# A change to a kernel

A Trainium2 kernel in raw Bass. Each change is traced through the code before it is run; then its result is given, and at the end why.

## The inputs

From the reference program:

~~~python
D_MODEL = 2048
BATCH = 1
SEQ = 256
DEPTH = 2
N_MIXERS = 4
WIDTH = D_MODEL
EPS = 1e-6
CONV_WIDTH = 31
HG_HEAD_DIM = 128
HG_HEADS = WIDTH // HG_HEAD_DIM
HG_CHUNK = 64
DA_HEAD_DIM = 128
DA_HEADS = WIDTH // (2 * DA_HEAD_DIM)
DA_V_DIM = 2 * DA_HEAD_DIM
ROPE_THETA = 500000.0
ROPE_DIM = DA_HEAD_DIM // 4
Q_BLOCK = 128
FN_GROUPS = 8
FN_GROUP_DIM = WIDTH // FN_GROUPS
N_CONV = len(range(0, DEPTH, N_MIXERS))
N_HGRN = len(range(1, DEPTH, N_MIXERS))
N_DIFF = len(range(2, DEPTH, N_MIXERS))
N_FNET = len(range(3, DEPTH, N_MIXERS))
DEPTH_2 = 1
NUM_MIXERS = 2
ATT_HEAD_DIM = 64
ATT_Q_HEADS = D_MODEL // ATT_HEAD_DIM
ATT_KV_HEADS = ATT_Q_HEADS // 8
ATT_GROUP = ATT_Q_HEADS // ATT_KV_HEADS
WINDOW = 128
ATT_BLOCK = WINDOW
ROPE_THETA_2 = 10000.0
QKV_WIDTH = (ATT_Q_HEADS + 2 * ATT_KV_HEADS) * ATT_HEAD_DIM
SSM_D_INNER = 2 * D_MODEL
SSM_HEAD_DIM = 64
SSM_HEADS = SSM_D_INNER // SSM_HEAD_DIM
SSM_GROUPS = 8
SSM_HEADS_PER_GROUP = SSM_HEADS // SSM_GROUPS
def setup_inputs(seed=0):
    out = dict(first_inputs(seed))
    for name, value in second_inputs(seed + 1).items():
        if name != "x":
            out[name + "_2"] = value
    return out
def setup_inputs(seed=0):
    import zlib
    import numpy as np
    out = dict(_drawn_inputs(seed))
    spreads = {}
    factors = {'conv_norm': 3.629,
     'conv_dw_b': 2.884,
     'conv_ln_g': 4.503,
     'conv_ln_b': 5.29,
     'hgrn_o_norm': 5.939,
     'mixer_norm_2': 8.0,
     'ffn_norm_2': 6.002,
     'attn_q_norm_2': 8.0,
     'attn_k_norm_2': 8.0,
     'attn_sinks_2': 41.104}
    for name, (base, spread) in spreads.items():
        noise = np.random.default_rng([zlib.crc32(name.encode()), seed]).standard_normal(out[name].shape)
        drawn = base * np.exp(spread * noise) if base else spread * noise
        out[name] = jnp.asarray(drawn.astype(out[name].dtype))
    for name, factor in factors.items():
        out[name] = (out[name] * factor).astype(out[name].dtype)
    return out
~~~

## The kernel

This version passes the check below. Parts that the changes do not touch are left out, as marked.

~~~python
from contextlib import ExitStack
import numpy as np
import concourse.bass as bass
from concourse import mybir
F32 = mybir.dt.float32
F32R = mybir.dt.float32r
I32 = mybir.dt.int32
ACT = mybir.ActivationFunctionType
ALU = mybir.AluOpType
AX = mybir.AxisListType
P = 128
D = 2048
S = 256
TB = S // P
KT = D // P
GC = 512
CK = 2
CPG = KT // CK
SLOTS = 4
EPS = 1e-6
# ... lines 21 to 25 left out
HPG = GC // P
HD = 64
QH = D // HD
KVH = QH // 8
D_FF = 5632
FKT = D_FF // P
FJ = D_FF // GC
FCH = FKT // CK
# ... lines 34 to 39 stand in the diff
    def __init__(self, iters, per_iter, chunk0, pair0, uses0, chunks=CPG, lead=0):
        self.chunk0, self.pair0, self.uses0 = chunk0, pair0, uses0
        assert iters == 1 or per_iter % 2 == 0
        self.uses_per = [sum(self.pair(k) == p for k in range(per_iter)) for p in range(2)]
        head = [(k, c) for cs in (range(chunks - 4), (chunks - 4, chunks - 3), (chunks - 2, chunks - 1))
                for k in range(lead) for c in cs]
        self.seq = head + [(k, c) for k in range(lead, per_iter) for c in range(chunks)]
        self.last = {k: i for i, (k, c) in enumerate(self.seq) if c == chunks - 1}
        self.chunks = chunks
        self.chunk1 = chunk0 + iters * len(self.seq)
# ... lines 50 to 52 left out
    def base(self, j):
        return self.chunk0 + j * len(self.seq)
    def done(self, j, k):
        return self.base(j) + self.last[k] + 1
    def use(self, j, k):
        return self.uses0[self.pair(k)] + j * self.uses_per[self.pair(k)] + k // 2
    def end(self, k):
        return self.last[k] + 1
# ... lines 61 to 70 left out
def is_first(j):
    return isinstance(j, int) and j == 0
class Hooks(dict):
    def put(self, tick, step):
        self.setdefault(tick, []).append(step)
        return self
    def later(self, ticks):
        return Hooks({t - ticks: steps for t, steps in self.items() if t >= ticks})
    def with_(self, other):
        for t, steps in other.items():
            self.setdefault(t, []).extend(steps)
        return self
def build(nc, t, out):
    ph = phases()
    ctx = ExitStack()
    with ctx:
        def sb(stack, name, shape, dt=F32):
            return stack.enter_context(nc.sbuf_tensor(name, shape, dt))
        def sem(name):
            return ctx.enter_context(nc.semaphore(name))
        raw = sb(ctx, "raw", [P, SLOTS, CK, GC])
        w_hi = sb(ctx, "w_hi", [P, SLOTS, CK, GC], F32R)
        w_lo = sb(ctx, "w_lo", [P, SLOTS, CK, GC], F32R)
        x = sb(ctx, "x", [P, TB, D])
        h_hi = sb(ctx, "h_hi", [P, KT, S], F32R)
        h_lo = sb(ctx, "h_lo", [P, KT, S], F32R)
# ... lines 97 to 108 stand in the diff
        lmask = sb(mix, "lmask", [P, len(LEVELS), P], I32)
        wmask = sb(mix, "wmask", [P, 3 * P])
        inv_freq = sb(mix, "inv_freq", [P, HD // 2])
        onorm = sb(mix, "onorm", [P, P])
        qkn = sb(mix, "qkn", [P, 2, HD])
# ... lines 114 to 119 stand in the diff
        y_lo = sb(conv_s, "y_lo", [P, KT, S], F32R)
        vpad = sb(conv_s, "vpad", [P, KT, VP])
        cy = sb(conv_s, "cy", [P, KT, S])
        szt = sb(conv_s, "szt", [P, KT, S])
        atok = sb(conv_s, "atok", [P, TB, GC])
        sg = sb(conv_s, "sg", [P, TB, GC])
        xT = szt
        ln_std = sb(conv_s, "ln_std", [P, S])
# ... lines 128 to 131 left out
        qtok = sb(hs, "qtok", [P, TB, GC])
        aftok = sb(hs, "aftok", [P, TB, GC])
        abtok = sb(hs, "abtok", [P, TB, GC])
        vtok = sb(hs, "vtok", [P, TB, GC])
        sz = sb(hs, "sz", [P, TB, GC])
        qT = sb(hs, "qT", [P, HPG, S])
        kf = sb(hs, "kf", [P, HPG, S])
        kb = sb(hs, "kb", [P, HPG, S])
        Bc = sb(hs, "Bc", [P, HPG, S])
        Xc = sb(hs, "Xc", [P, HPG, S])
        E = sb(hs, "E", [P, 2, 2, HPG, S])
        ST = sb(hs, "ST", [P, 2, HPG, 2, P])
# ... lines 144 to 163 left out
        mix.close()
        f_hi = sb(ctx, "f_hi", [P, FKT, S], F32R)
        f_lo = sb(ctx, "f_lo", [P, FKT, S], F32R)
        acc = ctx.enter_context(nc.psum_tensor("acc", [P, 2, TB, GC], F32))
        T = ctx.enter_context(nc.psum_tensor("T", [P, 4, 512], F32))
        T01 = T[:, 0:2, :]
        T23 = T[:, 2:4, :]
        raw_in = [sem(f"raw_in{s}") for s in range(SLOTS)]
        hi_ready, split_ready, chunk_used = sem("hi_ready"), sem("split_ready"), sem("chunk_used")
        pair_free = [sem("pair_free0"), sem("pair_free1")]
        small_in, table_in, x_in = sem("small_in"), sem("table_in"), [sem(f"x_in{k}") for k in range(4)]
        const_ready, feat_in, xT_in = sem("const_ready"), sem("feat_in"), [sem(f"xT_in{k}") for k in range(4)]
        lb_diff, lb_ready = sem("lb_diff"), sem("lb_ready")
        x_done = sem("x_done")
        n_sq, n_ms, n_std, n_rstd, n_T, n_hi, n_lo = (sem(f"norm_{s}") for s in ("sq", "ms", "std", "rstd", "T", "hi", "lo"))
# ... lines 179 to 186 stand in the diff
            sem(f"att_{s}") for s in ("cs", "ang", "ev", "sq", "ss", "std", "rope", "T", "cp"))
        a_s, a_sm, a_m, a_p, a_sink, a_pt, a_ptc, a_o, a_y, a_yT, a_hi, a_lo = (
            sem(f"att_{s}") for s in ("s", "sm", "m", "p", "sink", "pt", "ptc", "o", "y", "yT", "yhi", "ylo"))
        f_g, f_y, f_T, f_h, f_l = (sem(f"ffn_{s}") for s in ("g", "y", "T", "hi", "lo"))
        out_ready, out_done = sem("out_ready"), sem("out_done")
        def rounded(ap):
            return ap.bitcast(F32)
        def flat(ap):
            return ap.rearrange("p a b -> p (a b)")
        def group_columns(k):
            return slice(k * GC, (k + 1) * GC)
        def slots(base, i):
            return base + i, i % SLOTS, base * (16 // SLOTS) + 16 * (i // SLOTS + 1)
        block = ctx.enter_context(nc.Block())
        @block.sync
        def _(sp):
# ... lines 203 to 207 left out
            def stream(name, j, source, hooks=None):
                base = ph[name].base(j)
                for i, (k, c) in enumerate(ph[name].seq):
                    for f in (hooks or {}).get(i, ()):
                        f()
                    n, slot, _ = slots(base, i)
                    W, col = source(k)
                    if not (isinstance(n, int) and n < SLOTS):
                        sp.wait_ge(split_ready, n - SLOTS + 1)
                    sp.dma_start(raw[:, slot, :, :], W[c * CK * P:(c + 1) * CK * P, bass.ds(col, GC)]
                                 .rearrange("(k p) n -> p k n", p=P)).then_inc(raw_in[slot], 16)
            W = t["conv_w_in"][0]
            def ab(j):
                at = Hooks()
                if is_first(j):
                    for k in range(4):
                        at.put(k, lambda k=k: turned_in(k)).put(4 + k, lambda k=k: x_rows_in(k))
                stream("conv_ab", j, lambda k: (W, k * D + j * GC), at)
# ... lines 226 to 228 left out
            stream("conv_z", 0, lambda k: (W, 2 * D + k * GC))
            stream("conv_out", 0, lambda k: (t["conv_w_out"][0], k * GC))
            with sp.Fori(0, 4) as j:
                stream("hgrn", j, lambda k: (t["hgrn_w_in"][0], k * D + j * GC))
            stream("hgrn_z", 0, lambda k: (t["hgrn_w_in"][0], 4 * D + k * GC))
            stream("hgrn_out", 0, lambda k: (t["hgrn_w_out"][0], k * GC))
            stream("kv_q", 0, lambda k: (t["attn_w_qkv_2"][0], (k - 1) * GC if k else D))
            stream("att_out", 0, lambda k: (t["attn_w_o_2"][0], k * GC))
            with sp.Fori(0, FJ) as j:
                stream("gate_up", j, lambda k: (t[("ffn_w_gate_2", "ffn_w_up_2")[k]][0], j * GC))
            stream("down", 0, lambda k: (t["ffn_w_down_2"][0], k * GC))
            for k in range(4):
                sp.wait_ge(out_ready, k + 1)
                sp.dma_start(out.rearrange("a (b p) d -> p (a b) d", p=P)[:, :, group_columns(k)],
                             x[:, :, group_columns(k)]).then_inc(out_done, 16)
# ... lines 244 to 257 stand in the diff
                                        ALU.subtract).then_inc(split_ready, 1)
                if n >= 16 and n % 16 == 3 and n < 80:
                    v_out(n // 16 - 1)
        @block.tensor
        def _(pe):
            def transposes(dst, src, done):
                for q in range(4):
                    for tb in range(TB):
                        at = (q % 2) * S + tb * P
                        last = nc.tensor.transpose(dst[:, q // 2, at:at + P], src[:, tb, q * P:(q + 1) * P], ident[:, :])
                last.then_inc(done, 1)
            def stream(name, j, hi, lo, hooks=None, need=None):
                p = ph[name]
                base = p.base(j)
                for i, (k, c) in enumerate(p.seq):
                    n, slot, _ = slots(base, i)
                    if need is not None and k == 0:
                        need(c)
                    if c == 0 and not (isinstance(p.use(j, k), int) and p.use(j, k) == 0):
                        pe.wait_ge(pair_free[p.pair(k)], 2 * p.use(j, k))
                    pe.wait_ge(split_ready, n + 1)
                    for kk in range(CK):
                        for tb in range(TB):
                            kt = c * CK + kk
                            o, a = acc[:, p.pair(k), tb, :], slice(tb * P, (tb + 1) * P)
                            nc.tensor.matmul(o, hi[:, kt, a], w_hi[:, slot, kk, :], start=kt == 0, stop=False)
                            nc.tensor.matmul(o, hi[:, kt, a], w_lo[:, slot, kk, :], start=False, stop=False)
                            last = nc.tensor.matmul(o, lo[:, kt, a], w_hi[:, slot, kk, :], start=False,
                                                    stop=kt == p.chunks * CK - 1)
                    last.then_inc(chunk_used, 1)
                    for f in (hooks or {}).get(i, ()):
                        f()
# ... lines 290 to 327 left out
            def mean():
                for half in range(2):
                    pe.wait_ge(c_tap, 3 * GROUP_TAPS + (half + 1) * HALF_TAPS)
                    for kt in (range(14), range(14, KT))[half]:
                        last = nc.tensor.matmul(T[:, 2, 0:S], ones[:, :], cy[:, kt, :], start=kt == 0, stop=kt == KT - 1)
                last.then_inc(c_mean, 1)
            def variance():
                for q in range(4):
                    pe.wait_ge(c_sq, q + 1)
                    for i in range(4):
                        last = nc.tensor.matmul(T[:, 3, 0:S], ones[:, :],
                                                (atok, sg)[q % 2].rearrange("p a (b c) -> p (a b) c", c=S)[:, i, :],
                                                start=q == 0 and i == 0, stop=q == 3 and i == 3)
                    last.then_inc(c_var, 1)
            at = Hooks().put(5, lambda: v_turn(3))
            for k in range(3):
                at.put(8 * k + 12, lambda k=k: z_turn(k))
            stream("conv_z", 0, h_hi, h_lo, at)
            z_turn(3)
            mean()
            variance()
            stream("conv_out", 0, y_hi, y_lo, x_turns("conv_out", 1, (c_zc, 8)), lambda c: pe.wait_ge(c_lo, c // 2 + 1))
# ... lines 350 to 371 stand in the diff
                for h in range(HPG):
                    v = lambda s: vtok[:, s, h * P:(h + 1) * P]
                    for tb in range(TB):
                        o = T[:, tb, h * P:(h + 1) * P]
                        nc.tensor.matmul(o, ST[:, 1, h, tb, :], v(tb), start=True, stop=False)
# ... lines 377 to 385 stand in the diff
                    stream("hgrn", j, h_hi, h_lo, x_turns("conv_out", 1, None).later(32), normed(1))
                else:
                    stream("hgrn", j, h_hi, h_lo, process(j - 1))
            qaai(0)
            qaai(1)
# ... lines 391 to 403 left out
            def k_turn():
                pe.wait_ge(a_rp, 1)
                for h in range(KVH):
                    for tb in range(TB):
                        last = nc.tensor.transpose(T[:, h // 2, (h % 2) * S + tb * P:(h % 2) * S + tb * P + P],
                                                   kdup[:, tb, h, :, :].rearrange("p a b -> p (a b)"), ident[:, :])
                last.then_inc(a_T, 1)
# ... lines 411 to 427 left out
            def turn_p(g, i):
                for h in (2 * i, 2 * i + 1):
# ... lines 430 to 434 left out
                    for b in range(3):
                        last = nc.tensor.transpose(T[:, h % 2, b * P:(b + 1) * P], sm[:, h, b * P:(b + 1) * P], ident[:, :])
                    last.then_inc(a_pt, 1)
# ... lines 438 to 479 left out
        def _(act):
            A = nc.scalar.activation
# ... lines 482 to 493 left out
            def stream(name, j, hooks=None):
                base = ph[name].base(j)
                for i in range(len(ph[name].seq)):
                    n, slot, loads = slots(base, i)
                    act.wait_ge(raw_in[slot], loads)
                    if not (isinstance(n, int) and n < SLOTS):
                        act.wait_ge(chunk_used, n - SLOTS + 1)
                    A(w_hi[:, slot, :, :], raw[:, slot, :, :], ACT.Copy).then_inc(hi_ready, 1)
                    for f in (hooks or {}).get(i, ()):
                        f()
            def evacuate(name, j, k, norm, dst, func=ACT.Copy, done=None):
                act.wait_ge(n_rstd, norm + 1)
                act.wait_ge(chunk_used, ph[name].done(j, k))
                for tb in range(TB):
                    A(dst[:, tb, :], acc[:, ph[name].pair(k), tb, :], func, scale=rs[:, norm, tb:tb + 1]).then_inc(pair_free[ph[name].pair(k)], 1)
                nc.scalar.drain().then_inc(done, 1)
            def x_hi(s, k):
# ... lines 511 to 514 left out
                for q in range(4):
                    kt = 4 * k + q
                    src = xT[:, kt, :] if s == 0 else T[:, q // 2, (q % 2) * S:(q % 2 + 1) * S]
                    last = A(h_hi[:, kt, :], src, ACT.Copy, scale=feat[:, kt, R_NORM0 + s:R_NORM0 + s + 1])
                last.then_inc(n_hi, 1)
            def x_squares(s, k):
# ... lines 521 to 525 left out
                for tb in range(TB):
                    last = A(fg[:, tb, :], x[:, tb, group_columns(k)], ACT.Square, accum_out=ssq[:, tb, k:k + 1])
                last.then_inc(n_sq, 1)
            def x_std(s):
                act.wait_ge(n_ms, s + 1)
                A(rms[:, 1, :], rms[:, 0, :], ACT.Sqrt, scale=1.0 / D, bias=eps[:, 0:1]).then_inc(n_std, 1)
# ... lines 532 to 538 left out
            def bounds_out():
                act.wait_ge(lb_diff, 2)
                for d in range(2):
                    A(lbt[:, d, 1, :], lbt[:, d, 0, :], ACT.Sigmoid, scale=-1.0)
                    A(lbt[:, d, 0, :], lbt[:, d, 0, :], ACT.Sigmoid).then_inc(lb_ready, 1)
            def pad_copy(j):
                act.wait_ge(c_T, j + 1)
                for b in range(2):
                    A(vpad[:, bass.ds(4 * j + 2 * b, 2), PAD:PAD + S], T[:, b, :].rearrange("p (a b) -> p a b", a=2),
                      ACT.Copy).then_inc(c_pad, 1)
            def v_steps(j):
                return Hooks().put(2, lambda: b_out(j)).put(6, lambda: pad_copy(j))
            def a_out(j):
                if not is_first(j):
                    act.wait_ge(c_T, j)
                evacuate("conv_ab", j, 0, 0, atok, ACT.Copy, c_a)
            def b_out(j):
                evacuate("conv_ab", j, 1, 0, sg, ACT.Sigmoid, c_sg)
            def ab(j):
                at = Hooks()
                if is_first(j):
# ... lines 560 to 566 stand in the diff
            ab(0)
            ab(1)
            with act.Fori(2, 4) as j:
                ab(j)
            def z_out(k):
                if k:
                    act.wait_ge(c_zT, k)
                evacuate("conv_z", 0, k, 0, sg, ACT.Silu, c_z)
            def z_copy(k):
                act.wait_ge(c_zT, k + 1)
                for b in range(2):
                    A(szt[:, 4 * k + 2 * b:4 * k + 2 * b + 2, :].rearrange("p a b -> p (a b)"), T[:, b, :],
                      ACT.Copy).then_inc(c_zc, 1)
# ... lines 580 to 583 left out
            def layer_norm():
                z_out(3)
                z_copy(3)
                for q in range(4):
# ... lines 588 to 590 left out
                    A(flat((atok, sg)[q % 2]), flat(cy[:, 4 * q:4 * q + 4, :]), ACT.Square).then_inc(c_sq, 1)
                act.wait_ge(c_var, 4)
                A(ln_std[:, :], T[:, 3, 0:S], ACT.Sqrt, bias=eps[:, 0:1]).then_inc(c_std, 1)
# ... lines 594 to 596 left out
            def ln_act(q):
                act.wait_ge(c_n, q + 1)
                for kt in range(4 * q, 4 * q + 4):
                    last = A(cy[:, kt, :], cy[:, kt, :], ACT.Silu, scale=feat[:, kt, R_LNG:R_LNG + 1], bias=feat[:, kt, R_LNB:R_LNB + 1])
                last.then_inc(c_act, 1)
            def ln_hi(q):
                act.wait_ge(c_g, q + 1)
                A(y_hi[:, 4 * q:4 * q + 4, :], cy[:, 4 * q:4 * q + 4, :], ACT.Copy).then_inc(c_hi, 1)
            at = Hooks().put(3, layer_norm).put(4, lambda: ln_hi(1)).put(4, lambda: ln_act(2)).put(5, lambda: ln_hi(2))
            at.put(5, lambda: ln_act(3)).put(6, lambda: ln_hi(3))
            stream("conv_out", 0, at.with_(x_norm("conv_out", 1)))
            def raw_out(j, k, dst):
                if not is_first(j):
                    if k < 3:
                        act.wait_ge(g_T, 3 * (j - 1) + k + 1)
                    else:
                        act.wait_ge(g_av, j)
                evacuate("hgrn", j, k, 1, dst, ACT.Copy, g_raw)
            def q_copy(j):
                act.wait_ge(g_T, 3 * j + 1)
                if not is_first(j):
                    act.wait_ge(g_mm, 9 * j)
                A(flat(qT[:, :, :]), flat(T01), ACT.Copy).then_inc(g_act, 1)
            def gates(j, d):
                act.wait_ge(g_T, 3 * j + 2 + d)
                if not is_first(j):
                    act.wait_ge(g_on, j)
                s = Bc[:, :, :] if d == 0 else E[:, 1, 0, :, :]
# ... lines 625 to 643 stand in the diff
                A(flat(E[:, 1, 1, :, :]), flat(T01), ACT.Square).then_inc(g_o, 1)
            def o_std(j):
# ... lines 646 to 657 stand in the diff
                for k, dst in enumerate((qtok, aftok, abtok)):
                    at.put(8 * k + 10, lambda k=k, dst=dst: raw_out(j, k, dst))
                stream("hgrn", j, at)
            qaai(0)
            qaai(1)
            with act.Fori(2, 4) as j:
# ... lines 664 to 668 left out
            def hz_hi(k):
                act.wait_ge(g_yT, k + 1)
                for b in range(2):
                    A(flat(y_hi[:, 4 * k + 2 * b:4 * k + 2 * b + 2, :]), T[:, 2 + b, :], ACT.Copy).then_inc(g_hi, 1)
            at = Hooks().put(0, lambda: raw_out(3, 3, vtok)).with_(process(3))
# ... lines 674 to 676 left out
            def sines():
                act.wait_ge(a_ang, 1)
                A(cs[:, 0, :, :].rearrange("p a b -> p (a b)"), ang[:, 0, :, :].rearrange("p a b -> p (a b)"), ACT.Sin)
                A(cs[:, 1, :, :].rearrange("p a b -> p (a b)"), ang[:, 1, :, :].rearrange("p a b -> p (a b)"), ACT.Sin).then_inc(a_cs, 1)
            stream("hgrn_out", 0, at.later(32).with_(x_norm("hgrn_out", 2)).put(16, sines))
            def q_out(g):
# ... lines 683 to 687 left out
                A(asq[:, :, 0:w], src[:, :, 0:w], ACT.Square).then_inc(a_sq, 1)
            def q_std(g):
                act.wait_ge(a_ss, g + 2)
                w = 2 * KVH if g < 0 else 16
                A(ast[:, 1, 0:w], ast[:, 0, 0:w], ACT.Sqrt, scale=1.0 / HD, bias=eps[:, 0:1]).then_inc(a_std, 1)
            def qk_copy(g):
                act.wait_ge(a_T, g + 2)
                dst = kT if g < 0 else aqT
                for b in range(2):
                    A(flat(dst[:, 2 * b:2 * b + 2, :]), T[:, b, :], ACT.Copy).then_inc(a_cp, 1)
# ... lines 698 to 706 left out
            def p_copy(g, i):
                for h in (2 * i, 2 * i + 1):
# ... lines 709 to 711 left out
                    A(PT[:, h % 2, :], T[:, h % 2, 0:3 * P], ACT.Copy).then_inc(a_ptc, 1)
            def y_out_hi(g):
                act.wait_ge(a_yT, g + 1)
                for b in range(2):
                    A(flat(y_hi[:, 4 * g + 2 * b:4 * g + 2 * b + 2, :]), T[:, 2 + b, :], ACT.Copy).then_inc(a_hi, 1)
# ... lines 717 to 739 left out
            def f_hi_out(j):
                act.wait_ge(f_T, j + 1)
                for b in range(2):
                    A(f_hi[:, bass.ds(4 * j + 2 * b, 2), :], T[:, b, :].rearrange("p (a b) -> p a b", a=2),
                      ACT.Copy).then_inc(f_h, 1)
# ... lines 745 to 753 left out
        def _(dve):
            V = nc.vector
            TT = nc.vector.tensor_tensor
            STT = nc.vector.scalar_tensor_tensor
            def settle():
                return nc.vector.drain()
            def stream(name, j, hooks=None):
                base = ph[name].base(j)
                for i in range(len(ph[name].seq)):
                    n, slot, _ = slots(base, i)
                    dve.wait_ge(hi_ready, n + 1)
                    TT(w_lo[:, slot, :, :], raw[:, slot, :, :], rounded(w_hi[:, slot, :, :]), ALU.subtract).then_inc(split_ready, 1)
                    for f in (hooks or {}).get(i, ()):
                        f()
            def low(dst, src, hi, done):
                TT(dst, src, rounded(hi), ALU.subtract).then_inc(done, 1)
            def x_lo(s, k):
                dve.wait_ge(n_hi, 4 * s + k + 1)
                for q in range(4):
                    kt = 4 * k + q
                    src = xT[:, kt, :] if s == 0 else T[:, q // 2, (q % 2) * S:(q % 2 + 1) * S]
                    last = STT(out=h_lo[:, kt, :], in0=src,
                               scalar=feat[:, kt, R_NORM0 + s:R_NORM0 + s + 1], in1=rounded(h_hi[:, kt, :]),
                               op0=ALU.mult, op1=ALU.subtract)
                last.then_inc(n_lo, 1)
            def residual(name, k):
                dve.wait_ge(chunk_used, ph[name].done(0, k))
                for tb in range(TB):
                    TT(x[:, tb, group_columns(k)], acc[:, ph[name].pair(k), tb, :], x[:, tb, group_columns(k)],
                       ALU.add).then_inc(pair_free[ph[name].pair(k)], 1)
                settle().then_inc(out_ready if name == "down" else x_done, 1)
            def x_sums(s):
                dve.wait_ge(n_sq, 4 * (s + 1))
                V.tensor_reduce(rms[:, 0, :], ssq[:, :, :], AX.X, ALU.add).then_inc(n_ms, 1)
            def x_rstd(s):
                dve.wait_ge(n_std, s + 1)
                V.reciprocal(rs[:, s, :], rms[:, 1, :]).then_inc(n_rstd, 1)
            def x_norm(name, s):
                at = Hooks()
                for k in range(4):
                    e = ph[name].end(k)
                    at.put(e + 2, lambda k=k: residual(name, k)).put(e + 5, lambda k=k: x_lo(s, k))
                return at.put(ph[name].end(3) + 4, lambda: x_sums(s)).put(ph[name].end(3) + 6, lambda: x_rstd(s))
            def taps(j):
                for i in range(GROUP_TAPS):
                    half, tap, q = i // HALF_TAPS, i % HALF_TAPS // 2, i % 2
                    kt = bass.ds(4 * j + 2 * half + q, 1)
                    v = flat(vpad[:, kt, tap:tap + S])
                    w = flat(feat[:, kt, tap:tap + 1])
                    y = T[:, 2 + half, q * S:(q + 1) * S]
                    if i == 0:
                        dve.wait_ge(c_pad, 2 * (j + 1))
                    if tap == 0:
                        V.tensor_scalar(y, v, w, flat(feat[:, kt, R_DWB:R_DWB + 1]), ALU.mult, ALU.add).then_inc(c_tap, 1)
                        continue
                    dve.wait_ge(c_tap, j * GROUP_TAPS + i - 1)
                    STT(out=flat(cy[:, kt, :]) if tap == TAPS - 1 else y, in0=v, scalar=w, in1=y, op0=ALU.mult,
                        op1=ALU.add).then_inc(c_tap, 1)
            def bounds_in():
# ... lines 813 to 823 stand in the diff
                return cy[:, 4 * q:4 * q + 4, :]
            def layer_norm():
                settle()
                dve.wait_ge(c_mean, 1)
                for q in range(4):
                    TT(block_of(q), block_of(q), T[:, 2, 0:S].unsqueeze(1).to_broadcast([P, 4, S]), ALU.subtract).then_inc(c_d, 1)
                dve.wait_ge(c_std, 1)
                V.reciprocal(ln_rstd[:, :], ln_std[:, :])
                settle()
                for q in range(4):
                    TT(block_of(q), block_of(q), ln_rstd[:, :].unsqueeze(1).to_broadcast([P, 4, S]), ALU.mult).then_inc(c_n, 1)
# ... lines 835 to 838 left out
            def ln_gate(q):
                dve.wait_ge(c_zc, 8)
                dve.wait_ge(c_act, q + 1)
                TT(block_of(q), block_of(q), szt[:, 4 * q:4 * q + 4, :], ALU.mult).then_inc(c_g, 1)
            def ln_lo(q):
                dve.wait_ge(c_hi, q + 1)
                low(y_lo[:, 4 * q:4 * q + 4, :], block_of(q), y_hi[:, 4 * q:4 * q + 4, :], c_lo)
            at = Hooks().put(3, layer_norm).put(4, lambda: ln_lo(1)).put(4, lambda: ln_gate(2)).put(5, lambda: ln_lo(2))
            at.put(5, lambda: ln_gate(3)).put(6, lambda: ln_lo(3))
# ... lines 848 to 874 stand in the diff
            def bounds(c):
                n = HPG * S // (2 * c)
# ... lines 877 to 919 stand in the diff
                V.tensor_reduce(ssh[:, 0, :], E[:, 1, 1, :, :].rearrange("p a (b c) -> p (a b) c", c=P), AX.X, ALU.add).then_inc(g_ss, 1)
            def o_scale(j):
                dve.wait_ge(g_std, j + 1)
                V.reciprocal(ssh[:, 2, :], ssh[:, 1, :])
                settle()
                e = E[:, 1, 0, :, :].rearrange("p a (b c) -> p (a b) c", c=P)
                TT(e, e, ssh[:, 2, :].unsqueeze(2).to_broadcast([P, 8, P]), ALU.mult)
                settle()
# ... lines 928 to 940 stand in the diff
                stream("hgrn", j, x_norm("conv_out", 1).later(32) if is_first(j) else process(j - 1))
            qaai(0)
            qaai(1)
            with dve.Fori(2, 4) as j:
                qaai(j)
            def gate(k):
                dve.wait_ge(g_on, k + 1)
                dve.wait_ge(g_z, k + 1)
                TT(sz[:, :, :], sz[:, :, :], o_all[:, k, :, :], ALU.mult).then_inc(g_y, 1)
            def z_lo(k):
                for b in range(2):
                    dve.wait_ge(g_hi, 2 * k + b + 1)
                    kk = slice(4 * k + 2 * b, 4 * k + 2 * b + 2)
                    low(flat(hy_lo[:, kk, :]), T[:, 2 + b, :], flat(y_hi[:, kk, :]), g_lo)
# ... lines 955 to 958 left out
            def angles():
                V.tensor_copy(posf[:, :], posi[:, :])
                settle()
# ... lines 962 to 987 left out
                settle().then_inc(a_ang, 1)
# ... lines 989 to 997 left out
            def sums(g):
                dve.wait_ge(a_sq, g + 2)
                nh = KVH if g < 0 else 8
                V.tensor_reduce(ast[:, 0, 0:TB * nh].rearrange("p (a b) -> p a b", a=TB),
                                asq[:, :, 0:nh * HD].rearrange("p a (b c) -> p a b c", c=HD), AX.X, ALU.add).then_inc(a_ss, 1)
            def rope(g):
# ... lines 1004 to 1029 left out
                settle().then_inc(a_rp, 1)
            def masked(g, half):
                for h in range(4 * half, 4 * half + 4):
# ... lines 1033 to 1035 left out
                    STT(out=sm[:, h, :], in0=T[:, h % 4, 0:3 * P], scalar=HD ** -0.5, in1=wmask[:, :],
                        op0=ALU.mult, op1=ALU.add).then_inc(a_sm, 1)
            def maxima(g):
# ... lines 1039 to 1050 left out
                settle().then_inc(a_m, 1)
            def finish(g):
# ... lines 1053 to 1060 left out
                TT(ay[:, :, :].rearrange("p a (b c) -> p (a b) c", c=HD), T23.rearrange("p a (b c) -> p (a b) c", c=HD),
                   ast[:, 6, :].unsqueeze(2).to_broadcast([P, 16, HD]), ALU.mult).then_inc(a_y, 1)
# ... lines 1063 to 1078 left out
            def u_out(j):
                dve.wait_ge(f_g, j + 1)
                dve.wait_ge(chunk_used, ph["gate_up"].done(j, 1))
                for tb in range(TB):
                    STT(out=fg[:, tb, :], in0=acc[:, ph["gate_up"].pair(1), tb, :], scalar=rs[:, 3, tb:tb + 1], in1=fg[:, tb, :],
                        op0=ALU.mult, op1=ALU.mult).then_inc(pair_free[ph["gate_up"].pair(1)], 1)
                settle().then_inc(f_y, 1)
# ... lines 1086 to 1134 left out
~~~

## The check

Each version is built for the chip and then run in the instruction-level simulator with its race detector on. The run must end, and the outputs must be finite and agree with the reference within bounds. A version can fail by a data race, a semaphore race, a deadlock, NaN or inf, wrong values, a read of memory that it has not written, or a refusal by the build. The simulator fills memory that was never written with NaN and refuses most reads of bytes that still belong to an earlier tile. The race detector takes semaphore waits and drains, with what follows from them, as order. Queue order serves between TensorE's matmuls and transposes, except in the row-tile case below; on another engine it does not order a compute instruction's write after an earlier compute instruction's read, whatever the distance. It also counts as data races, when nothing orders them, two engines on one PSUM bank and 32-partition quadrant, reads included; two matmuls from different row tiles of one tiling mode into one bank and quadrant; and two Pool instructions in which different Q7 cores both read or both write the same 16 partitions, the cores being counted from each operand's start partition. A wait on an engine's compute instruction covers its earlier compute instructions. Most reads of SBUF or PSUM bytes last written under another tensor's name are refused, padding included.

## Change 1, to the kernel above

~~~diff
--- before.py
+++ after.py
@@ -34,6 +34,8 @@
 LEVELS = [64, 32, 16, 8, 4, 2, 1]
 TWO_PI = 2 * np.pi
 LN_MIN = 2.0 ** -64
+FIRST_LOWS = 2 * CPG
+ACT_TAKES = 4
 (R_DWB, R_LNG, R_LNB, R_NORM0, R_NORM1, R_NORM2, R_NORM3, R_F0, R_F1, R_B0, R_B1) = range(TAPS, TAPS + 11)
 ROWS = TAPS + 11
 class Phase:
@@ -97,12 +99,12 @@
         fg = sb(ctx, "fg", [P, TB, GC])
         ident = sb(ctx, "ident", [P, P])
         feat = sb(ctx, "feat", [P, KT, ROWS])
-        eps = sb(ctx, "eps", [P, 1])
+        eps = sb(ctx, "eps", [P, 2])
         ssq = sb(ctx, "ssq", [P, TB, 4])
         rms = sb(ctx, "rms", [P, 2, TB])
         rs = sb(ctx, "rs", [P, 4, TB])
         none = sb(ctx, "none", [P, 2])
-        sb(ctx, "align_turned", [P, 24])
+        sb(ctx, "align_turned", [P, 56])
         mix = ExitStack()
         y_hi = sb(mix, "y_hi", [P, KT, S], F32R)
         ones = sb(mix, "ones", [P, P])
@@ -114,6 +116,7 @@
         sinks = sb(mix, "sinks", [P, QH])
         posi = sb(mix, "posi", [P, TB], I32)
         lbt = sb(mix, "lbt", [P, 2, 2, KT])
+        lbj = sb(mix, "lbj", [P, 2, 2, HPG])
         cs = sb(mix, "cs", [P, 2, TB, HD // 2])
         sb(mix, "align_low", [P, 24])
         conv_s = ExitStack()
@@ -179,8 +182,8 @@
         c_a, c_sg, c_v, c_T, c_pad, c_tap = (sem(f"conv_{s}") for s in ("a", "sg", "v", "T", "pad", "tap"))
         c_z, c_zT, c_zc, c_mean, c_d, c_sq, c_var, c_std, c_n, c_act, c_g, c_hi, c_lo = (
             sem(f"ln_{s}") for s in ("z", "zT", "zc", "mean", "d", "sq", "var", "std", "n", "act", "g", "hi", "lo"))
-        g_raw, g_T, g_act, g_aff, g_D, g_E, g_G, g_mm, g_S = (
-            sem(f"hgrn_{s}") for s in ("raw", "T", "act", "aff", "D", "E", "G", "mm", "S"))
+        g_raw, g_T, g_act, g_lb, g_D, g_E, g_G, g_mm, g_S = (
+            sem(f"hgrn_{s}") for s in ("raw", "T", "act", "lb", "D", "E", "G", "mm", "S"))
         g_av, g_o, g_ss, g_std, g_on, g_z, g_y, g_yT, g_hi, g_lo = (
             sem(f"hgrn_{s}") for s in ("av", "o", "ss", "std", "on", "z", "y", "yT", "yhi", "ylo"))
         a_cs, a_ang, a_ev, a_sq, a_ss, a_std, a_rp, a_T, a_cp = (
@@ -244,14 +247,16 @@
             sp.wait_ge(out_done, 64)
         @block.gpsimd
         def _(pool):
-            nc.gpsimd.memset(eps[:, :], EPS).then_inc(const_ready, 1)
+            nc.gpsimd.memset(eps[:, 0:1], EPS).then_inc(const_ready, 1)
+            nc.gpsimd.memset(eps[:, 1:2], LN_MIN).then_inc(const_ready, 1)
             nc.gpsimd.memset(ones[:, :], 1.0 / D).then_inc(const_ready, 1)
             nc.gpsimd.memset(vpad[:, :, :], 0.0).then_inc(const_ready, 1)
             def v_out(j):
                 pool.wait_ge(c_a, j + 1)
                 pool.wait_ge(c_sg, j + 1)
                 nc.gpsimd.tensor_tensor(atok[:, :, :], atok[:, :, :], sg[:, :, :], ALU.mult).then_inc(c_v, 1)
-            for n in range(ph["conv_out"].chunk0):
+            pool.wait_ge(split_ready, FIRST_LOWS)
+            for n in range(FIRST_LOWS, ph["conv_out"].chunk0):
                 pool.wait_ge(hi_ready, n + 1)
                 slot = n % SLOTS
                 nc.gpsimd.tensor_tensor(w_lo[:, slot, :, :], raw[:, slot, :, :], rounded(w_hi[:, slot, :, :]),
@@ -350,22 +355,22 @@
             def turn(j, i, src):
                 pe.wait_ge(g_raw, 4 * j + i + 1)
                 if i == 2:
-                    pe.wait_ge(g_act, 5 * j + 1)
+                    pe.wait_ge(g_act, 7 * j + 1)
                 elif i == 0 and not is_first(j):
                     pe.wait_ge(g_o, 2 * j)
                 transposes(T23 if i == 1 else T01, src, g_T)
-            def level(j, l):
-                pe.wait_ge(g_G, 9 * j + l + 1)
-                if l:
-                    pe.wait_ge(g_S, 9 * j + l)
-                e = E[:, l % 2, :, :, :]
+            def level(j, s):
+                pe.wait_ge(g_G, 9 * j + s + 1)
+                if s:
+                    pe.wait_ge(g_S, 9 * j + s)
+                e = E[:, (s + 1) % 2, :, :, :]
                 for h in range(HPG):
                     for b in range(2):
                         o = T[:, h // 2, (h % 2) * S + b * P:(h % 2) * S + b * P + P]
                         sl = slice(b * P, (b + 1) * P)
-                        tl = slice((1 - b) * P, (2 - b) * P) if l == 0 else sl
-                        q = qT[:, h, tl] if l == 1 else e[:, 1, h, tl]
-                        last = nc.tensor.matmul(o, e[:, 0, h, sl], q, start=True, stop=True)
+                        tl = slice((1 - b) * P, (2 - b) * P) if s == 1 else sl
+                        g, q = (e[:, 1, h, sl], qT[:, h, tl]) if s == 0 else (e[:, 0, h, sl], e[:, 1, h, tl])
+                        last = nc.tensor.matmul(o, g, q, start=True, stop=True)
                 last.then_inc(g_mm, 1)
             def av(j):
                 pe.wait_ge(g_S, 9 * j + 9)
@@ -377,9 +382,10 @@
                         last = nc.tensor.matmul(o, ST[:, 0, h, 1 - tb, :], v(1 - tb), start=False, stop=True)
                 last.then_inc(g_av, 1)
             def process(j):
-                at = Hooks().put(0, lambda: turn(j, 0, qtok)).put(1, lambda: turn(j, 1, aftok)).put(3, lambda: turn(j, 2, abtok))
-                for l in range(9):
-                    at.put(10 + 2 * l, lambda l=l: level(j, l))
+                at = Hooks().put(0, lambda: turn(j, 0, qtok)).put(1, lambda: turn(j, 1, aftok)).put(2, lambda: turn(j, 2, abtok))
+                at.put(7, lambda: level(j, 0))
+                for s in range(1, 9):
+                    at.put(10 + 2 * s, lambda s=s: level(j, s))
                 return at.put(28, lambda: av(j))
             def qaai(j):
                 if is_first(j):
@@ -560,7 +566,7 @@
                     for k in range(4):
                         at.put(k, lambda k=k: x_hi(0, k)).put(6 + k // 2, lambda k=k: x_squares(0, k))
                     at.put(8, lambda: x_std(0)).put(9, tables).put(12, bounds_out)
-                    act.wait_ge(const_ready, 3)
+                    act.wait_ge(const_ready, 4)
                 else:
                     at = v_steps(j - 1)
                 stream("conv_ab", j, at.put(10, lambda: a_out(j)))
@@ -625,19 +631,36 @@
                 a = (T23, T01)[d]
                 A(flat(s), flat(a), ACT.Sigmoid)
                 A(flat((kf, kb)[d][:, :, :]), flat(a), ACT.Sigmoid, scale=-1.0).then_inc(g_act, 1)
-            def ln(j, d):
-                act.wait_ge(g_aff, 2 * j + d + 1)
+            def ln_f(j, d):
+                act.wait_ge(g_lb, j + 1)
+                act.wait_ge(g_act, 7 * j + 3)
                 s = Bc[:, :, :] if d == 0 else E[:, 1, 0, :, :]
-                A(flat(s), flat(s), ACT.Ln).then_inc(g_act, 1)
-            def exp(j, l):
-                act.wait_ge(g_D, 8 * j + max(l, 1))
-                e = E[:, l % 2, :, :, :].rearrange("p a b c -> p (a b c)")
+                for h in range(HPG):
+                    last = A(s[:, h, :], s[:, h, :], ACT.Ln, scale=lbj[:, d, 1, h:h + 1], bias=lbj[:, d, 0, h:h + 1])
+                last.then_inc(g_act, 1)
+            def ln_k(j, d):
+                act.wait_ge(g_G, 9 * j + 1)
+                k = (kf, kb)[d]
+                for h in range(HPG):
+                    last = A(k[:, h, :], k[:, h, :], ACT.Ln, scale=lbj[:, d, 1, h:h + 1], bias=eps[:, 1:2])
+                last.then_inc(g_act, 1)
+            def exp(j, s):
+                act.wait_ge(g_D, 8 * j + s)
+                e = E[:, (s + 1) % 2, :, :, :].rearrange("p a b c -> p (a b c)")
                 A(e, e, ACT.Exp).then_inc(g_E, 1)
-            def take(j, l):
-                act.wait_ge(g_mm, 9 * j + l + 1)
-                if l == 0 and not is_first(j):
+            def take(j, s):
+                act.wait_ge(g_mm, 9 * j + s + 1)
+                if s == 0 and not is_first(j):
                     act.wait_ge(g_av, j)
-                A(ST[:, l, :, :, :].rearrange("p a b c -> p (a b c)"), flat(T01), ACT.Copy).then_inc(g_S, 1)
+                if s < 2:
+                    A(ST[:, 1 - s, :, :, :].rearrange("p a b c -> p (a b c)"), flat(T01), ACT.Copy).then_inc(g_S, 1)
+                    return
+                c = LEVELS[s - 2]
+                for i in range(P // c):
+                    r, o = slice(i * c, (i + 1) * c), (i ^ 1) * c
+                    last = A(ST[r, 1, :, :, o:o + c].rearrange("p a b c -> p (a b) c"),
+                             flat(T01[r, :, :]).rearrange("p (a c) -> p a c", c=P)[:, :, o:o + c], ACT.Copy)
+                last.then_inc(g_S, 1)
             def o_out(j):
                 act.wait_ge(g_av, j + 1)
                 A(flat(E[:, 1, 0, :, :]), flat(T01), ACT.Copy).then_inc(g_o, 1)
@@ -646,12 +669,14 @@
                 act.wait_ge(g_ss, j + 1)
                 A(ssh[:, 1, :], ssh[:, 0, :], ACT.Sqrt, scale=1.0 / P, bias=eps[:, 0:1]).then_inc(g_std, 1)
             def process(j):
-                at = Hooks().put(3, lambda: q_copy(j)).put(4, lambda: gates(j, 0)).put(6, lambda: gates(j, 1))
-                at.put(6, lambda: ln(j, 0)).put(8, lambda: ln(j, 1)).put(10, lambda: exp(j, 0))
-                for l in range(2):
-                    at.put(13 + 2 * l, lambda l=l: take(j, l))
-                for l in range(2, 9):
-                    at.put(11 + 2 * l, lambda l=l: exp(j, l))
+                at = Hooks().put(3, lambda: q_copy(j)).put(4, lambda: gates(j, 0)).put(5, lambda: gates(j, 1))
+                for d in range(2):
+                    at.put(6 + d, lambda d=d: ln_f(j, d)).put(8 + d, lambda d=d: ln_k(j, d))
+                at.put(10, lambda: take(j, 0))
+                for s in range(1, 9):
+                    at.put(11 + 2 * s, lambda s=s: exp(j, s))
+                    if s < ACT_TAKES:
+                        at.put(13 + 2 * s, lambda s=s: take(j, s))
                 return at.put(30, lambda: o_out(j)).put(31, lambda: o_std(j))
             def qaai(j):
                 at = x_norm("conv_out", 1).later(32) if is_first(j) else Hooks().put(0, lambda: raw_out(j - 1, 3, vtok)).with_(process(j - 1))
@@ -813,11 +838,11 @@
                 for d, (r0, r1) in enumerate(((R_F0, R_F1), (R_B0, R_B1))):
                     TT(lbt[:, d, 0, :], feat[:, :, r1], feat[:, :, r0], ALU.subtract).then_inc(lb_diff, 1)
             dve.wait_ge(feat_in, 16)
+            at = Hooks()
             for k in range(4):
-                x_lo(0, k)
-            x_sums(0)
-            x_rstd(0)
-            bounds_in()
+                at.put(k, lambda k=k: x_lo(0, k))
+            at.put(7, lambda: x_sums(0)).put(8, lambda: x_rstd(0)).put(9, bounds_in)
+            stream("conv_ab", 0, at)
             with dve.Fori(0, 4) as j:
                 taps(j)
             def block_of(q):
@@ -848,27 +873,40 @@
             dve.wait_ge(split_ready, ph["conv_out"].chunk0)
             stream("conv_out", 0, at.with_(x_norm("conv_out", 1)))
             dve.wait_ge(lb_ready, 2)
+            V.tensor_scalar(lbt[:, :, 0, :], lbt[:, :, 0, :], LN_MIN, None, ALU.max)
+            settle()
             dve.wait_ge(table_in, 16 * 8)
-            def affine(j, d):
-                dve.wait_ge(g_act, 5 * j + (2, 3)[d])
-                k = (kf, kb)[d]
-                s = Bc if d == 0 else E[:, 1, 0, :, :]
+            def bounds_of(j):
+                if not is_first(j):
+                    dve.wait_ge(g_act, 7 * j)
+                V.tensor_copy(lbj[:, :, :, :], lbt[:, :, :, bass.ds(4 * j, 4)]).then_inc(g_lb, 1)
+            def diagonal(j):
+                dve.wait_ge(g_act, 7 * j + 3)
                 for h in range(HPG):
-                    lb = lbt[:, d, 0, bass.ds(4 * j + h, 1)]
-                    ob = lbt[:, d, 1, bass.ds(4 * j + h, 1)]
-                    V.tensor_scalar(s[:, h, :], s[:, h, :], ob, lb, ALU.mult, ALU.add)
-                    V.tensor_scalar(k[:, h, :], k[:, h, :], ob, None, ALU.mult)
-                settle()
-                s = s[:, :, :].rearrange("p a b -> p (a b)")
-                V.tensor_scalar(s, s, LN_MIN, None, ALU.max).then_inc(g_aff, 1)
-            def scans(j):
-                dve.wait_ge(g_act, 5 * j + 5)
+                    V.tensor_scalar(E[:, 1, 1, h, :], kf[:, h, :], lbj[:, 0, 1, h:h + 1], None, ALU.mult)
+                settle()
+                for h in range(HPG):
+                    last = STT(out=E[:, 1, 1, h, :], in0=kb[:, h, :], scalar=lbj[:, 1, 1, h:h + 1],
+                               in1=E[:, 1, 1, h, :], op0=ALU.mult, op1=ALU.add)
+                last.then_inc(g_G, 1)
+            def scan_f(j):
+                dve.wait_ge(g_act, 7 * j + 4)
+                for h in range(HPG):
+                    V.tensor_tensor_scan(Bc[:, h, :], Bc[:, h, :], Bc[:, h, :], 0.0, ALU.add, ALU.bypass)
+            def scan_b(j):
+                dve.wait_ge(g_act, 7 * j + 5)
                 lf = E[:, 1, 0, :, :]
                 for h in range(HPG):
-                    V.tensor_tensor_scan(Bc[:, h, :], Bc[:, h, :], Bc[:, h, :], 0.0, ALU.add, ALU.bypass)
                     V.tensor_tensor_scan(Xc[:, h, 1:S], lf[:, h, 0:S - 1], lf[:, h, 0:S - 1], 0.0, ALU.add, ALU.bypass)
                 V.memset(Xc[:, :, 0:1], 0.0)
                 settle()
+            def keys(j, d):
+                dve.wait_ge(g_act, 7 * j + 6 + d)
+                if d == 0:
+                    TT(kf[:, :, :], kf[:, :, :], Bc[:, :, :], ALU.subtract)
+                else:
+                    TT(kb[:, :, :], kb[:, :, :], Xc[:, :, :], ALU.add)
+                    settle()
             def halves(a, c):
                 v = a.rearrange("p h (b two c) -> p (h b) two c", two=2, c=c)
                 return v[:, :, 0, :], v[:, :, 1, :]
@@ -877,43 +915,33 @@
                 f = halves(Bc[:, :, :], c)[0][:, :, c - 1:c]
                 b = halves(Xc[:, :, :], c)[1][:, :, 0:1]
                 return f.to_broadcast([P, n, c]), b.to_broadcast([P, n, c])
-            def width(l):
-                return P if l == 0 else LEVELS[l - 2]
-            def diffs(j, l):
-                e = E[:, l % 2, :, :, :]
-                if l >= 2:
-                    dve.wait_ge(g_mm, 9 * j + l - 1)
-                if l == 1:
-                    TT(e[:, 0, :, :], kf[:, :, :], kb[:, :, :], ALU.add)
-                    return
-                c = width(l)
+            def width(s):
+                return P if s == 1 else LEVELS[s - 2]
+            def diffs(j, s):
+                e = E[:, (s + 1) % 2, :, :, :]
+                if s >= 2:
+                    dve.wait_ge(g_mm, 9 * j + s - 1)
+                c = width(s)
                 rf, rb = bounds(c)
-                fl, fr = halves(Bc[:, :, :], c)
-                bl, br = halves(Xc[:, :, :], c)
+                fr, bl = halves(Bc[:, :, :], c)[1], halves(Xc[:, :, :], c)[0]
+                kl, kr = halves(kf[:, :, :], c)[0], halves(kb[:, :, :], c)[1]
                 gl, gr = halves(e[:, 0, :, :], c)
                 ql, qr = halves(e[:, 1, :, :], c)
-                TT(gl, rf, fl, ALU.subtract)
-                TT(gr, br, rb, ALU.subtract)
+                TT(gl, rf, kl, ALU.add)
+                TT(gr, kr, rb, ALU.subtract)
                 TT(ql, rb, bl, ALU.subtract)
                 TT(qr, fr, rf, ALU.subtract).then_inc(g_D, 1)
-            def weigh(j, l):
-                if l == 1:
-                    settle().then_inc(g_G, 1)
-                    return
-                e = E[:, l % 2, :, :, :]
-                dve.wait_ge(g_E, 8 * j + max(l, 1))
-                c = width(l)
-                gl, gr = halves(e[:, 0, :, :], c)
-                TT(gl, gl, halves(kf[:, :, :], c)[0], ALU.mult)
-                TT(gr, gr, halves(kb[:, :, :], c)[1], ALU.mult)
+            def weigh(j, s):
+                e = E[:, (s + 1) % 2, :, :, :]
+                dve.wait_ge(g_E, 8 * j + s)
                 TT(e[:, 1, :, :], e[:, 1, :, :], qT[:, :, :], ALU.mult).then_inc(g_G, 1)
-            def take(j, l):
-                settle()
-                dve.wait_ge(g_mm, 9 * j + l + 1)
+            def take(j, s):
+                settle()
+                dve.wait_ge(g_mm, 9 * j + s + 1)
                 ps = flat(T01)
                 V.memset(none[:, :], 0.0)
                 V.copy_predicated(ST[:, 1, :, :, :].rearrange("p a b c -> p (a b) c"),
-                                  lmask[:, l - 2, :].unsqueeze(1).to_broadcast([P, 8, P]),
+                                  lmask[:, s - 2, :].unsqueeze(1).to_broadcast([P, 8, P]),
                                   ps.rearrange("p (a c) -> p a c", c=P)).then_inc(g_S, 1)
             def o_norm(j):
                 dve.wait_ge(g_o, 2 * (j + 1))
@@ -928,13 +956,14 @@
                 TT(o_all[:, bass.ds(j, 1), :, :].rearrange("p z a (b c) -> p (z a b) c", c=P), e,
                    onorm[:, :].unsqueeze(1).to_broadcast([P, 8, P]), ALU.mult).then_inc(g_on, 1)
             def process(j):
-                at = Hooks().put(5, lambda: affine(j, 0)).put(7, lambda: affine(j, 1)).put(9, lambda: scans(j)).put(9, lambda: diffs(j, 0))
-                for l in range(9):
-                    if l > 2:
-                        at.put(11 + 2 * l, lambda l=l: take(j, l - 1))
-                    at.put(11 + 2 * l, lambda l=l: weigh(j, l))
-                    if l < 8:
-                        at.put(11 + 2 * l, lambda l=l: diffs(j, l + 1))
+                at = Hooks().put(2, lambda: bounds_of(j)).put(6, lambda: diagonal(j)).put(8, lambda: scan_f(j)).put(9, lambda: scan_b(j))
+                at.put(10, lambda: keys(j, 0)).put(11, lambda: keys(j, 1)).put(12, lambda: diffs(j, 1))
+                for s in range(1, 9):
+                    if s > ACT_TAKES:
+                        at.put(11 + 2 * s, lambda s=s: take(j, s - 1))
+                    at.put(11 + 2 * s, lambda s=s: weigh(j, s))
+                    if s < 8:
+                        at.put(12 + 2 * s, lambda s=s: diffs(j, s + 1))
                 at.put(29, lambda: take(j, 8))
                 return at.put(30, lambda: o_norm(j)).put(31, lambda: o_scale(j))
             def qaai(j):
~~~

### Trace

1. Hunks in order.
- Constants `FIRST_LOWS = 16` and `ACT_TAKES = 4`.
- `eps` becomes [P, 2], `align_turned` grows by 128 bytes, and `lbj` adds 64 bytes. `g_aff` is renamed `g_lb`.
- Pool writes `eps` in two memsets and starts its low parts at chunk 16.
- PE: `g_act` counts 7 per group, levels are renumbered, and the diagonal comes first.
- ACT: `const_ready` 4, `ln_f`, `ln_k`, and takes 0 to 3.
- DVE: it streams `conv_ab` 0, clamps `lbt`, and gains `bounds_of`, `diagonal`, `keys` and shorter `diffs` and `weigh`.

2. Space. Growth is under 256 bytes per partition. Allocations in lines 128 to 131 and 144 to 163 are left out, so no total can be formed.

3. Constants. Pool's four memsets raise `const_ready` to 4, and ACT waits for 4, so `eps[:, 1:2]` is written before `ln_k` uses it as bias. Waits on `const_ready` in unseen lines are not judged.

4. Who raises `split_ready`? DVE does chunks 0 to 15 through `stream("conv_ab", 0, at)`. Pool has `pool.wait_ge(split_ready, FIRST_LOWS)` before chunk 16, so the two incrementers are ordered. `v_out` at chunk 19 gives index 0, as before. For Pool's `w_lo` slot 0 at chunk 16, `hi_ready` 17 implies `chunk_used` 13, so PE has read chunk 12.

5. Can the first stream lock? DVE tick k waits for `n_hi` k+1, which ACT gives at its own tick k. `x_sums` at tick 7 needs all the squares: ACT finishes them at tick 7, and its tick-7 split waits only for `chunk_used` 4. The last `x_rows_in` precedes SP's chunk 7, after a wait for `split_ready` 3. `x_rstd` at tick 8 needs `x_std` at ACT tick 8, which needs DVE tick 7. No cycle appears.

6. `g_act` for group j: q_copy 7j+1, gates 7j+2 and 7j+3, `ln_f` 7j+4 and 7j+5, `ln_k` 7j+6 and 7j+7. `scan_f`, `scan_b`, and `keys` 0 and 1 wait for 4, 5, 6 and 7 in turn. PE's turn 2 waits for 7j+1, so T01 has been copied out. PE waits there at tick 2 for ACT tick 3, whose split of chunk base+3 needs only `chunk_used` base. That closes.

7. Level 0. `diagonal` waits for 7j+3, which puts both T01 reads of `gates(j, 1)` behind it. It writes `E[:, 1, 1]`, drains, adds the second product and raises `g_G` to 9j+1. `gates(j, 1)` uses `E[:, 1, 0]`, which is disjoint. PE reads `e[:, 1, h, sl]` with e = `E[:, 1]`, the same bytes. `ln_k` overwrites kf and kb only after `g_G` 9j+1. For the old group's bytes in `E[:, 1, 1]`, the drain in `o_scale` follows the sum that read them.

8. Is `lbj` ordered? `bounds_of` at DVE tick 2 waits for `g_act` 7j, so the old `ln_k` reads are over. ACT waits for `g_lb` j+1. `diagonal` reads `lbj` on DVE at tick 6, and no drain stands between. Does a semaphore chain cover it? The tick-6 split needs hi of chunk base+6, hence `chunk_used` base+3, hence the low part of chunk base+2, which precedes `bounds_of`. The chain stops one instruction short, and `g_act` 7j+3 does not pass through `g_lb`. This is a read after a write with four large DVE operations between them. The Trainium skill's VectorE page measures that one intervening operation removes the stale read. The check's stated strictness, whatever the distance, concerns writes after reads. The value is sound; how the detector treats this pair stays a risk.

9. Same-engine writes after reads. kf is read by `diagonal` and written by `keys(0)`, with drains in `diagonal` and `scan_b` between the first kf reads and that write; the kb reads lie before the `scan_b` drain. `E[:, 1, 0]` is read by `scan_b`, which drains before `diffs(2)`. Xc is read by `diffs(8)` and rewritten next group, after the drain in take 8. `lbj` is read by `diagonal` and rewritten next group, again past drains.

10. E buffers for levels. Step s uses `E[:, (s+1)%2]`: s=1 uses 0, s=2 uses 1, s=8 uses 1. `diffs(s)` waits for `g_mm` 9j+s-1, so level s-2 is done: s=2 waits for 9j+1 (level 0), s=8 for 9j+7 (level 6). `diffs(1)` reuses buffer 0 from the previous level 7, passed by that group's take 8. PE reads of g written by ACT's exp are covered, as `weigh` waits for `g_E` before raising `g_G`. Counts are `g_D` 8, `g_E` 8, `g_G` 1+8 and `g_mm` 9.

11. Takes. ACT does s = 0, 1, 2, 3. DVE has s = 4 to 7 from ticks 21 to 27, and 8 at tick 29. That is nine `g_S` increments, each behind the previous through `level`. Take 0 writes all of `ST[:, 1]`, and take 1 writes `ST[:, 0]`. For s=2, c=64: rows 0:64 take columns 64:128 and rows 64:128 take 0:64. For s=3, c=32: starts 0, 32, 64, 96 with columns 32, 0, 96, 64. Partition starts are quadrant multiples, and both views are [c, 8, c]. `lmask`'s contents are unseen, but sibling blocks are exactly the pairs that `halves` computes. DVE take 4 waits for `g_mm` 9j+5, behind ACT's take 3.

12. Deadlock over ticks. PE level s at 10+2s waits for weigh at DVE 11+2s and the previous take at 11+2s (take 0 at ACT 10). ACT's split there needs `chunk_used` base+8+2s, which PE has passed. exp(s) at ACT 11+2s needs `diffs(s)` at DVE 10+2s. On ACT take(s), for s = 1 to 3, precedes exp(s+1) in the same tick; its level needs only weigh(s) and older takes. The last, `av` at PE 28, waits for DVE 29, which needs `chunk_used` base+26. Open throughout.

13. Arithmetic. kf becomes ln k - Bc, so `rf + kl` is ln k + rf - fl. kb becomes ln k + Xc, so `kr - rb` is the old right side plus ln k. Exponents stay at or below about zero. `LN_MIN` as bias keeps ln finite when a sigmoid is zero, and the `lbt` clamp does the same for f. The diagonal multiplies each k by its own `lbj[:, d, 1]`. The extra rounding is of the size of existing cancellation in Bc.

14. Operands. Scale and bias pointers are [P, 1] fp32. `lbj` is filled by a copy of [P, 2, 2, 4]. All added two-input DVE operations start at partition 0, in one quadrant.

15. Weighing. No cycle, count mismatch or wrong index was found. The riskiest new access is DVE's read of `lbj` in `diagonal`, closed only by the low-part operations between it and `bounds_of`; if the detector refuses that, the failure would be B. Unseen space lines are a smaller risk. The forecast is a pass.

Verdict before the run: it passes the check (chance of passing: 70 in 100).

### Result

The version failed with a data race.

~~~text
RaceCondition: Single-core race (core 0)
READ(lbj) without proper synchronization with prior op WRITE(lbj) which is DVE instruction #644, but this READ is only synchronized with DVE instructions through #643.
Prior Instruction I-14004 : DVE TensorCopy out=[dt.float32@lbj_set:[[16, 128], [1, 16]]] in=[dt.float32@lbt_set:[[64, 128], [16, 4], [1, 4]]]  update:S[hgrn_lb]++1
Current Instruction I-14014 : DVE TensorScalarPtr wait:S[hgrn_act]>=3 out=[dt.float32@E_set+3072:[[4096, 128], [1, 256]]] in=[dt.float32@kf_set:[[1024, 128], [1, 256]], dt.float32@lbj_set+4:[[16, 128], [1, 1]]] op0=AluOpType.mult reverse0=False op1=AluOpType.bypass reverse1=False apply_transpose=False is_tensor_scalar_addr=False is_scalar_tensor_tensor=False is_tensor_tensor_scan=False negate_second_output=False 
~~~

## Trying a fix

Steps 8 and 15 of the trace found this pair. WRITE(lbj), #644 (I-14004), is the copy in `bounds_of`; the READ, I-14014, is the first multiply in `diagonal`. Its g_act>=3 wait orders DVE only through #643. It needs the copy's own completion, hgrn_lb.

~~~diff
--- before.py
+++ after.py
@@ -882,4 +882,5 @@
                 V.tensor_copy(lbj[:, :, :, :], lbt[:, :, :, bass.ds(4 * j, 4)]).then_inc(g_lb, 1)
             def diagonal(j):
+                dve.wait_ge(g_lb, j + 1)
                 dve.wait_ge(g_act, 7 * j + 3)
                 for h in range(HPG):
~~~

The copy of group j raises `g_lb` to j+1, so the new wait orders every `lbj` read in `diagonal` behind it. The copy stands earlier in DVE's own queue and depends on nothing after tick 2, so no cycle arises. No increment is added, and the next one follows on the same engine. Space is unchanged. The remaining risk is a later fault hidden by this early stop, such as the split takes or the rounding of the logarithmic keys. Chance of passing: 86 in 100.

The patched version passed the check.

The run confirms that this read was the only fault the check could find; it was not run on a chip. The wait cures the fault: it names the copy's own increment and adds no order beyond that. No part of the change is given up. "It needs the copy's own completion" holds, but a `settle()` in `bounds_of` after the copy, or first in `diagonal`, would supply it too.

## Why change 1 failed

The deciding rule is in the check: semaphore waits and drains are order. The Trainium skill's VectorE page agrees that DVE's pipeline flush does not make a same-engine read-after-write safe. Before the change, `affine` took its scalars from `lbt`, which ACT had filled and DVE had waited for through `lb_ready`.

On a chip harm is unlikely: the same page measured that one intervening DVE operation removes the stale read, and the subtractions of ticks 3 to 6 stand between. That measurement was not made on this kernel.

The trace in hindsight. Step 8 found the exact pair and the exact gap ("The chain stops one instruction short"), then let it pass. It took the phrase "whatever the distance", said of a write after a read, as room for four operations to serve here. But the check says first that the detector takes "semaphore waits and drains, with what follows from them, as order"; distance is not on that list. The measurement on the VectorE page concerns stale values on silicon, not what the detector accepts. The refusal was therefore decidable before the run.

Step 15 then called the read "closed only by the low-part operations", which closes nothing under that rule, and forecast a pass. The recounted numbers in steps 4, 5, 11 and 12 hold, and the patched version passed with them unchanged.

To carry over. When a change moves a DVE operand into a buffer that DVE itself fills earlier, follow each semaphore chain back to its exact DVE instruction. If it ends before the write and no drain stands between, the check reports a race, however many operations intervene.
